# A change to a kernel

A Trainium2 kernel in Tile. Each change is traced through the code before it is run; then its result is given, and at the end why.

## The inputs

From the reference program:

~~~python
D_MODEL = 1024
BATCH = 1
SEQ = 512
DEPTH = 2
CHUNK = 64
N_MIXERS = 2
N_CONV_LAYERS = (DEPTH + 1) // 2
N_SSD_LAYERS = DEPTH // 2
N_MOD = 6
EPS = 1e-6
SC_WIDTH = 3
M_EXPAND = 2
M_D_INNER = M_EXPAND * D_MODEL
M_HEAD_DIM = 64
M_N_HEADS = M_D_INNER // M_HEAD_DIM
M_N_GROUPS = 8
M_HEADS_PER_GROUP = M_N_HEADS // M_N_GROUPS
M_D_STATE = 128
M_CONV_WIDTH = 4
M_CONV_DIM = M_D_INNER + 2 * M_N_GROUPS * M_D_STATE
M_IN_DIM = M_D_INNER + M_CONV_DIM + M_N_HEADS
SSD_CHUNK = CHUNK
D_FF = -(-8 * D_MODEL // (3 * 256)) * 256
DEPTH_2 = 1
HEAD_DIM = 64
A_HEADS = 8
A_KV_HEADS = 2
A_WINDOW = 128
B_HEADS = 8
B_KV_GROUPS = 2
CMP_BLOCK = 32
CMP_STRIDE = 16
CMP_HIDDEN = 256
SLC_BLOCK = 64
SLC_TOPK = 16
NSA_WINDOW = 512
NUM_BUCKETS = 32
MAX_DISTANCE = 128
D_FF_2 = 2816
CONV_WIDTH = 3
Q_BLOCK = 128
NEG = -1e30
BIG = 1e30
A_Q_DIM = A_HEADS * HEAD_DIM
A_KV_DIM = A_KV_HEADS * HEAD_DIM
B_Q_DIM = B_HEADS * HEAD_DIM
B_KV_DIM = B_KV_GROUPS * HEAD_DIM
def setup_inputs(seed=0):
    out = dict(first_inputs(seed))
    for name, value in second_inputs(seed + 1).items():
        if name != "x":
            out[name + "_2"] = value
    return out
def setup_inputs(seed=0):
    import zlib
    import numpy as np
    out = dict(_drawn_inputs(seed))
    spreads = {}
    factors = {'m_conv_b': 7.031,
     'm_d': 3.149,
     'm_norm_g': 8.0,
     'norm_mix_2': 8.0,
     'attn_sinks_2': 64.0,
     'cmp_pos_k_2': 8.0,
     'cmp_pos_v_2': 11.042,
     'norm_ffn_2': 4.268,
     'conv_b_2': 8.0}
    for name, (base, spread) in spreads.items():
        noise = np.random.default_rng([zlib.crc32(name.encode()), seed]).standard_normal(out[name].shape)
        drawn = base * np.exp(spread * noise) if base else spread * noise
        out[name] = __import__('jax').numpy.asarray(drawn.astype(out[name].dtype))
    for name, factor in factors.items():
        out[name] = (out[name] * factor).astype(out[name].dtype)
    return out
~~~

## The kernel

This version passes the check below. Parts that the changes do not touch are left out, as marked.

~~~python
import math
from contextlib import ExitStack
import numpy as np
import concourse.bass as bass
import concourse.tile as tile
from concourse import mybir
from concourse._compat import with_exitstack
from concourse.masks import make_identity
import concourse._compat as _compat
def _warn_once_fixed(msg, *args, **kwargs):
    pass
_compat.warn_once_per_call_stack = _warn_once_fixed
# ... lines 13 to 22 left out
OP = mybir.AluOpType
PSUM = bass.MemoryType.PSUM
EPS = 1e-6
D = 1024
T = 512
FF = 2816
KD = 8
KF = 22
def dram(ap, off, pat):
    return bass.AP(tensor=ap.tensor, offset=ap.offset + off, ap=pat)
class WeightStream:
    def __init__(self, nc, pool, raw_bufs, split_bufs):
        self.nc, self.pool = nc, pool
        self.rb, self.sb = raw_bufs, split_bufs
        self.items, self.subs = [], []
        self.loaded = self.split = self.used = 0
    def add(self, loads, shape, subs):
        self.items.append({"loads": loads, "shape": shape, "raw": None})
        for s in subs:
            self.subs.append((len(self.items) - 1, s))
    def add_in(self, w, cols, kd=KD, group=128):
        n = sum(c for _, c in cols)
        row = w.shape[-1]
        loads, o = [], 0
        for c0, c in cols:
            loads.append(((slice(None), slice(o, o + c)), dram(w, c0, [[row, 128], [128 * row, kd], [1, c]])))
            o += c
        subs = [(slice(None), slice(j, min(j + group, n))) for j in range(0, n, group)]
        self.add(loads, [kd, n], subs)
    def add_out(self, w, half, k0, nk):
        row = w.shape[-1]
        src = dram(w, k0 * 128 * row + half * 512, [[row, 128], [128 * row, nk], [1, 512]])
        subs = [(slice(j, min(j + 2, nk)), slice(None)) for j in range(0, nk, 2)]
        self.add([((slice(None), slice(None)), src)], [nk, 512], subs)
    def _load(self, upto):
        while self.loaded < min(upto + 1, len(self.items)):
            it = self.items[self.loaded]
            a, b = it["shape"]
            raw = self.pool.tile([128, 2048], F32, name="wraw", bufs=self.rb)
            it["raw"] = raw[:, :a * b].rearrange("p (a b) -> p a b", b=b)
            for (sa, sb), src in it["loads"]:
                self.nc.sync.dma_start(it["raw"][:, sa, sb], src)
            self.loaded += 1
    def _split(self, upto):
        while self.split < min(upto + 1, len(self.subs)):
            i, s = self.subs[self.split]
            self._load(i)
            raw = self.items[i]["raw"][:, s[0], s[1]]
            a, b = raw.shape[1], raw.shape[2]
            h = self.pool.tile([128, 1024], F32R, name="wh", bufs=self.sb)
            l = self.pool.tile([128, 1024], F32R, name="wl", bufs=self.sb)
            h = h[:, :a * b].rearrange("p (a b) -> p a b", b=b)
            l = l[:, :a * b].rearrange("p (a b) -> p a b", b=b)
            self.nc.scalar.activation(h, raw, AF.Copy)
            self.nc.vector.tensor_tensor(l, raw, h.bitcast(F32), OP.subtract)
# ... lines 78 to 90 left out
def kernel_body(ctx: ExitStack, tc: tile.TileContext, I, out, stop=None):
    nc = tc.nc
    pe, act, dve, pool, sync = nc.tensor, nc.scalar, nc.vector, nc.gpsimd, nc.sync
    const = ctx.enter_context(tc.tile_pool(name="const", bufs=1))
    wpool = ctx.enter_context(tc.tile_pool(name="wpool", bufs=3))
    keep = ctx.enter_context(tc.tile_pool(name="keep", bufs=1))
    phase = {}
    dpool = ctx.enter_context(tc.tile_pool(name="dpool", bufs=1, space=bass.MemoryType.DRAM))
    ctx.enter_context(tc.manual_schedule())
    ws = WeightStream(nc, wpool, 2, 4)
    def ps(name="ps"):
        return phase["psum"][1].tile([128, 512], F32, name=name, bufs=phase["banks"][name])
    def open_pool(key, name, **kw):
        st = ExitStack()
        phase[key] = (st, st.enter_context(tc.tile_pool(name=name, bufs=1, **kw)))
    def open_psum(name, **banks):
        if "psum" in phase:
            close_pool("psum")
        phase["banks"] = banks
        open_pool("psum", name, space=PSUM)
    def close_pool(key):
        phase.pop(key)[0].close()
    def work(shape, name, bufs=1, dt=F32):
        return phase["work"][1].tile(shape, dt, name=name, bufs=bufs)
    def hidden():
        return phase["hid"][1].tile([128, T], F32, name="hid", bufs=phase["nhid"])
    def tmp(name="t512", bufs=None, n=512, dt=F32):
        return work([128, n], name, bufs or phase.get("ntmp", 4), dt)
    def col(name="c1", bufs=8, n=1):
        return keep.tile([128, n], F32, name=name, bufs=bufs)
    open_psum("psum0", ps=5, py=2, pf=1)
    ident = const.tile([128, 128], F32, name="ident")
    make_identity(nc, ident)
    ones = const.tile([128, 128], F32, name="ones")
    nc.gpsimd.memset(ones, 1.0)
    def plan():
# ... lines 127 to 130 left out
        for j in range(4):
            for g in (1, 2, 0):
                ws.add_in(I["a_w_in"], [(g * D + j * 256, 256)])
        outw(I["a_w_out"], 8)
        for j in range(0, KF // 2):
            ws.add_in(I["f_w_in"][0], [(j * 256, 256)])
            ws.add_in(I["f_w_in"][0], [(FF + j * 256, 256)])
        outw(I["f_w_out"][0], KF)
# ... lines 139 to 144 left out
        for j in range(0, KF // 2):
            ws.add_in(I["f_w_in"][1], [(j * 256, 256)])
            ws.add_in(I["f_w_in"][1], [(FF + j * 256, 256)])
        outw(I["f_w_out"][1], KF)
        w2 = I["w_in_2"][0]
        def cmp_w1(w, i):
            ws.add([((slice(None), slice(None)), dram(w, i * 512 * 256, [[256, 128], [128 * 256, 4], [1, 256]]))],
# ... lines 152 to 171 left out
        for j in range(0, KF // 2):
            ws.add_in(w2, [(j * 256, 256)])
            ws.add_in(w2, [(FF + j * 256, 256)])
        outw(I["w_ffn_out_2"], KF)
    plan()
    def columns(src, rows, name, where=const):
        dst = where.tile([128, rows], F32, name=name)
        parts = []
        for r0 in range(0, rows, 128):
            n = min(128, rows - r0)
            t = work([128, 128], "tcol", 9)
            pool.dma_start(t[:n], dram(src, r0 * 128, [[128, n], [1, 128]]))
            parts.append((r0, n, t))
        def rest():
            for r0, n, t in parts:
                p = ps()
                pe.transpose(p[:, :n], t[:n], ident[:n, :n])
                dve.tensor_copy(dst[:, r0:r0 + n], p[:, :n])
        return dst, rest
    open_pool("ada", "ada")
    open_pool("work", "w0")
    c_col = const.tile([128, 8], F32, name="c_col")
    t8 = work([8, 128], "t8")
    sync.dma_start(t8, dram(I["c"], 0, [[128, 8], [1, 128]]))
    p0 = ps()
    pe.transpose(p0[:, :8], t8, ident[:8, :8])
    act.activation(c_col, p0[:, :8], AF.Silu)
    mod = dpool.tile([24, 512], F32, name="mod")
# ... lines 200 to 209 stand in the diff
        i, s, k = n // 6, (n // 3) % 2, n % 3
        b, g = ada_tile([128, 512], "yg", 4)[:64], None
        dve.memset(b, 0.0)
        for q in range(2):
            sync.dma_start(b[32 * q:32 * q + 1, :], dram(I["ada_b"], n * D + q * 512, [[512, 1], [1, 512]]))
        if k == 1:
            dve.tensor_scalar(b, b, 1.0, None, op0=OP.add)
        if k:
            g = ada_tile([128, 512], "yg", 4)[:64]
            dve.memset(g, 1.0)
            for q in range(2):
                sync.dma_start(g[32 * q:32 * q + 1, :], dram(I["norm_g"], (4 * i + 2 * s + k - 1) * D + q * 512, [[512, 1], [1, 512]]))
        ada_in[n] = b, g
    def ada_first(n, s, raw):
        if s == 0:
            ada_ps[n] = ps("pf")
# ... lines 226 to 237 stand in the diff
        act.activation(o, p[64:], AF.Copy)
        dve.tensor_tensor(o, o, p[:64], OP.add)
        if g is not None:
# ... lines 241 to 256 stand in the diff
            pe.matmul(p[32 * q:32 * q + 32, :], ones[:, :32], acc[:, 512 * q:512 * q + 512], start=True, stop=True,
                      tile_position=(0, 32 * q))
        o = ada_tile([128, 512], "yg", 4)[:64]
        dve.tensor_tensor(o, p[:64], b, OP.add)
        if g is not None:
            dve.tensor_tensor(o, o, g, OP.mult)
        for q in range(2):
# ... lines 264 to 278 stand in the diff
                if n not in ada_in:
                    ada_begin(n)
                elif not self.todo or self.todo[0][0] != n:
                    ada_end(n)
            if self.todo:
                n, s = self.todo.pop(0)
                ada_step(n, s, self.ready.pop(0))
                self.load()
    def row(name, n):
        t = work([128, D], name)
        pool.dma_start(t, dram(mod[0:1, 0:1], n * D, [[0, 128], [1, D]]))
        return t
    def bcast(name, src, off, n=D):
        t = work([128, n], name)
        pool.dma_start(t, dram(src, off, [[0, 128], [1, n]]))
        return t
    x = []
    saved = dpool.tile([T, D], F32, name="saved")
    def open_x(name, src):
        open_pool("x", name, side="right")
        x[:] = [phase["x"][1].tile([128, D + 1], F32, name=f"x{b}") for b in range(4)]
        for b in range(4):
            pool.memset(x[b][:, D:], 32.0 * math.sqrt(EPS))
            sync.dma_start(x[b][:, :D], dram(src, b * 128 * D, [[D, 128], [1, D]]))
    open_pool("early", "early", side="right")
    early = phase["early"][1]
    mhalf = const.tile([128, 8], F32, name="mhalf")
    pool.memset(mhalf, -0.5)
    def rsqrt(v, n=1):
        y = col(f"r{n}", 4, n)
        pool.tensor_tensor(y, v, mhalf[:, :n], OP.pow)
        return y
    def mean_square(src, n, name="ms"):
        m = col(name, 6)
        junk = work([128, D + 1], "junk", 1, BF16)
        act.activation(junk[:, :n], src, AF.Square, scale=1.0 / 32.0, accum_out=m)
        return m
    class Split:
        def __init__(self):
            self.h = [keep.tile([128, 4, T], F32R, name=f"xh{i}") for i in range(2)]
            self.l = [keep.tile([128, 4, T], F32R, name=f"xl{i}") for i in range(2)]
            self.first = []
        def H(self, kt):
            return self.h[kt // 4][:, kt % 4, :]
# ... lines 323 to 334 stand in the diff
            for i in range(2):
                sl = slice(512 * i, 512 * i + 512)
                dve.tensor_tensor(h[:, sl], x[b][:, sl], A[i], OP.mult)
    def diagonal(r):
        d = work([128, 128], "diag", 2)
        dve.tensor_scalar(d, ident, r, None, op0=OP.mult)
        return d
    def turn(b, diag, B, X, tag):
        h = hx.pop(b)
        r = []
        for i in range(2):
            p = ps(tag)
            for k in range(4):
                kt = 4 * i + k
                o = p[:, k * 128:(k + 1) * 128]
                if B is not None:
                    lhsT, rhs = B(kt)
                    pe.matmul(o, lhsT, rhs, start=True, stop=False)
                pe.matmul(o, h[:, kt * 128:(kt + 1) * 128], diag, start=(B is None), stop=True)
            p3 = p.rearrange("p (k t) -> p k t", k=4)
            act.activation(X.h[i][:, :, b * 128:(b + 1) * 128], p3, AF.Copy)
            r.append(p3)
# ... lines 357 to 361 left out
    def shift_rows(n):
        t = work([8, 128], "shift")
        pool.dma_start(t, dram(mod[0:1, 0:1], n * D, [[128, 8], [1, 128]]))
        return lambda kt: (t, ident[:8, kt:kt + 1].to_broadcast([8, 128]))
    def gemm_in(X, w, p, n=128, nk=KD, o=0):
# ... lines 367 to 381 left out
    class First:
        def __init__(self, X, ns):
            self.X, self.ns, self.w, self.p = X, ns, [], []
        def begin(self, upto):
            while len(self.w) < min(upto, len(self.ns)):
                i = len(self.w)
                self.w.append(ws.get(len(self.ns) - 1 - i))
                self.p.append(ps())
# ... lines 390 to 396 left out
    def gx(X, n=128, tag="ps"):
# ... lines 398 to 401 left out
        return gemm_in(X, ws.get(), ps(tag), n=n)
    TAIL = 4
    class OutHalf:
        def __init__(self, hid, nk, half, bufs=5):
            self.hid, self.nk, self.half, self.bufs = hid, nk, half, bufs
            self.banks = None
            self.tail = TAIL if half else 2
            self.parts, self.W, self.k = {}, {}, 0
        def split(self, k):
            if k < self.nk and k not in self.parts:
                h = work([128, T], "hh", self.bufs, F32R)
                l = work([128, T], "hl", self.bufs, F32R)
                act.activation(h, self.hid[k], AF.Copy)
# ... lines 415 to 418 left out
                self.banks = [ps(t) for t in (("py", "py", "pf", "ps") if self.half else ("ps",) * 4)]
# ... lines 420 to 441 left out
        def run(self, done):
            k0, nk, self.bufs = self.k, self.nk, 5
# ... lines 444 to 455 left out
    def sublayer_out(hid, nk, G, A, B, first=None, gain=None, save=False, begun=None):
        yg, ss, t, r1, ms, dg, tp = {}, {}, {}, {}, {}, {}, {}
        X = Split() if first else None
        F = First(X, first) if first else None
        def half_done(b, bank):
            if gain is not None:
                xb = x[b][:, :512]
                dve.scalar_tensor_tensor(xb, bank, gain, xb, op0=OP.mult, op1=OP.add)
                return
            m = mean_square(bank, 512)
            ss[b] = col("ss", 4)
            pool.tensor_scalar(ss[b], m, EPS, None, op0=OP.add)
            yg[b] = ada_tile([128, 512], "yg", 4)
            dve.tensor_tensor(yg[b], bank, G[:, :512], OP.mult)
        def stats(b, bank):
# ... lines 471 to 474 left out
            t[b] = tmp()
            dve.tensor_tensor(t[b], bank, G[:, 512:], OP.mult)
            v = col("v1", 4)
            pool.tensor_tensor(v, m, ss[b], OP.add)
            r1[b] = rsqrt(v)
        def update(b):
            lo, hi = x[b][:, :512], x[b][:, 512:D]
            if gain is None:
                dve.scalar_tensor_tensor(lo, yg[b], r1[b], lo, op0=OP.mult, op1=OP.add)
            dve.scalar_tensor_tensor(hi, t[b], gain if gain is not None else r1[b], hi, op0=OP.mult, op1=OP.add)
            if save:
                pool.dma_start(saved[b * 128:(b + 1) * 128, :], x[b][:, :D])
            ms[b] = mean_square(x[b], D + 1)
        def normed(b):
            ms[b] = rsqrt(ms[b])
            if first:
                scale_rows(b, [A])
        def tail_done(b, bank):
            if not first:
# ... lines 494 to 500 stand in the diff
            if b > 1:
                tp[b - 2] = turn(b - 2, dg[b - 2], B, X, "ps")
            if b:
                update(b - 1)
            if b > 1:
                low(b - 2, tp[b - 2], X)
            if b:
                normed(b - 1)
            stats(b, bank)
            if b:
                dg[b - 1] = diagonal(ms[b - 1])
            if b == 3:
                ws.prefetch(4)
                update(3)
                normed(3)
                finish_first(X, F, B, dg, tp, lambda: dg.__setitem__(3, diagonal(ms[3])))
        (begun or OutHalf(hid, nk, 0)).run(half_done)
        OutHalf(hid, nk, 1).run(tail_done)
        return X
# ... lines 520 to 531 left out
    def conv(src, taps, bias):
# ... lines 533 to 535 left out
        for d in range(1, n):
            dve.scalar_tensor_tensor(y[:, d:], src[:, :T - d], taps[n - 1 - d], y[:, d:], op0=OP.mult, op1=OP.add)
        return y
    def conv_swiglu(X):
        hid = []
        for j in range(0, KF, 2):
            us = []
            for i in range(2):
                p = gx(X)
                f = j + i
                us.append(conv(p, [cw2[:, 44 * k + f:44 * k + f + 1] for k in range(3)], cb2[:, f:f + 1]))
            for i in range(2):
                p = gx(X)
                f = KF + j + i
# ... lines 550 to 553 left out
                hid.append(h)
        return hid
    def swiglu(X, fill=None):
        hid = []
        for j in range(0, KF, 2):
            g = []
            for _ in range(2):
                p = gx(X)
                t = tmp()
                act.activation(t, p, AF.Silu)
                g.append(t)
            if fill and j:
                fill()
            for i, t in enumerate(g):
                p = gx(X)
                if fill and j:
                    fill()
                h = hidden()
                dve.tensor_tensor(h, t, p, OP.mult)
                hid.append(h)
        return hid
    def ssd(X):
        wp = phase["work"][1]
# ... lines 577 to 584 left out
        pool.dma_start(brow, dram(I["m_dt_bias"], 0, [[0, 128], [1, 32]]))
        pool.dma_start(arow, dram(I["m_a_log"], 0, [[0, 128], [1, 32]]))
        pool.dma_start(drow, dram(I["m_d"], 0, [[0, 128], [1, 32]]))
# ... lines 588 to 591 left out
        pool.dma_start(bias_rep, dram(bias_row[0:1, 0:1], 0, [[0, 128], [384, 16], [1, 384]]))
        p_dt = gx(X, 32)
        dtT = tmp()
        act.activation(dtT[:32], p_dt[:32], AF.Copy)
# ... lines 596 to 599 left out
        def b3(r):
            return r[:, None, :].to_broadcast(S)
        def r3(t):
            return t.rearrange("p (c h) -> p c h", c=4)
        def dt_step():
# ... lines 605 to 607 left out
            dve.tensor_tensor(r3(v), r3(p[:, :128]), b3(brow), OP.add)
# ... lines 609 to 612 left out
            dve.tensor_scalar(q, u, 2.0, None, op0=OP.add)
# ... lines 614 to 617 left out
            for k in (15, 13, 11, 9, 7, 5, 3):
                dve.scalar_tensor_tensor(q, q, 2.0 / k, s2, op0=OP.add, op1=OP.mult)
            dve.scalar_tensor_tensor(q, q, 2.0, s, op0=OP.add, op1=OP.mult)
            dve.scalar_tensor_tensor(dt, v, 0.0, q, op0=OP.max, op1=OP.add)
# ... lines 622 to 631 left out
        def row_step():
# ... lines 633 to 635 left out
            act.activation(csT[:32], pt[:32], AF.Copy)
            pool.dma_start(csd, csT[:32])
            load_cs(0)
        hid = []
# ... lines 640 to 679 left out
        def load_cs(g):
            if g < G:
                csb = st.setdefault(g, {})["csb"] = work([128, R, T], "csb")
                pool.dma_start(csb, dram(csd[0:1, 0:1], 4 * g * T, [[0, 128], [T, R], [1, T]]))
        def part1(g):
# ... lines 685 to 689 left out
            dve.tensor_tensor(mm.rearrange("p (c t) -> p c t", c=4), p.rearrange("p (c t) -> p c t", c=4),
                              upper[:, None, :].to_broadcast([128, 4, 128]), OP.mult)
            dve.tensor_tensor(d["seg"], d["seg"], mm[:, None, :].to_broadcast([128, R, T]), OP.mult)
            dve.tensor_tensor(d["ce"], d["ce"],
                              d["C"][:, None, 128:].to_broadcast([128, R, 384]), OP.mult)
        def turn_b(g):
# ... lines 696 to 700 left out
            act.activation(bt, p[:, :384], AF.Copy)
        def part2(g):
# ... lines 703 to 705 left out
            for j in range(2):
# ... lines 707 to 709 left out
                for dst, sc, n in ((xdt, dt, 4), (xde, dte, 3)):
                    dve.tensor_tensor(dst[:, :n, 128 * j:128 * j + 128].rearrange("p c (h e) -> p c h e", h=2),
                                      p.rearrange("p (c h e) -> p c h e", c=4, h=2)[:, :n],
                                      r3(sc)[:, :n, 4 * g + 2 * j:4 * g + 2 * j + 2, None].to_broadcast([128, n, 2, P]),
                                      OP.mult)
        def part3(g):
# ... lines 716 to 719 left out
            for c in range(3):
                if c != 1:
                    p = ps()
                pp.append(p[:, 256 * (c % 2):256 * (c % 2) + 256])
                pe.matmul(pp[c], d["bt"][:, cut(c)], d["xde"][:, c, :], start=True, stop=True)
            for c in range(3):
# ... lines 726 to 728 left out
                else:
                    dve.tensor_tensor(S1.rearrange("p (h e) -> p h e", h=R),
                                      states[c].rearrange("p (h e) -> p h e", h=R),
                                      r3(dec)[:, c, hs, None].to_broadcast([128, R, P]), OP.mult)
                    dve.tensor_tensor(S1, S1, pp[c], OP.add)
                states.append(S1)
        def part4(g, j):
            d = st[g]
            p = ps("py")
            for e in range(2):
                h = 2 * j + e
                for c in range(4):
                    o = p[64 * e:64 * e + 64, cut(c)]
                    pe.matmul(o, d["xdt"][:, c, 64 * h:64 * h + 64], d["seg"][:, h, cut(c)], start=True, stop=(c == 0),
                              tile_position=(0, 64 * e))
                    if c:
                        pe.matmul(o, d["S"][c][:, 64 * h:64 * h + 64], d["ce"][:, h, cut(c - 1)], start=False, stop=True,
                                  tile_position=(0, 64 * e))
            y = tmp()
            f = 2 * g + j
            dve.scalar_tensor_tensor(y, d[f"x{j}"], dcol[:, f:f + 1], p, op0=OP.mult, op1=OP.add)
# ... lines 750 to 753 left out
        def part5(g):
# ... lines 755 to 759 left out
            v = col("v4", 2, 4)
            dve.tensor_scalar(v, p[:, :4], EPS, None, op0=OP.add)
            d["r"] = rsqrt(v, 4)
        def part6(g):
            d = st.pop(g)
            p = ps("pf" if g == G - 1 else "ps")
            for c in range(4):
                pe.matmul(p[:, cut(c)], d["r"][:, c:c + 1].to_broadcast([128, 128]), ident, start=True, stop=True)
            for j in range(2):
# ... lines 769 to 771 left out
                hid.append(h)
        todo = {}
        def at(n, *fs):
            todo.setdefault(n, []).extend(fs)
# ... lines 776 to 807 left out
        for n in range(6 * G):
            gemm(n)
            for f in todo.pop(n, []):
# ... lines 811 to 821 left out
    def bias_tables():
# ... lines 823 to 828 left out
        sync.dma_start(last, dram(I["rel_bias_table_2"], 31 * 16 + 8, [[0, 32], [1, 8]]))
        yield
        ohr = work([33, 1024], "onehotr", 1, F32R)
        act.activation(ohr, oh[:, :1024], AF.Copy)
# ... lines 833 to 837 left out
        for s0 in range(0, 55, 28):
# ... lines 839 to 844 left out
            l3 = low[:, :8 * n].rearrange("p (s h) -> p s h", h=8)
            dve.tensor_copy(l3, p3[:, 1])
            dve.tensor_tensor(cmp_bias[:, :, s0:s0 + n].rearrange("p h s -> p s h"), p3[:, 0], l3, OP.add)
        for k in range(2):
            p = ps()
            pe.matmul(p[:8, :384], tab[:, 8 * k:8 * k + 8], oh[:, 1024 + 512 * k:1024 + 512 * k + 384], start=True, stop=True)
            r = work([8, 384], "brow8", 2)
            act.activation(r, p[:8, :384], AF.Copy)
            pool.dma_start(bias_row[8 * k:8 * k + 8, :], r)
        yield
    def attention(X):
        att = phase["att"][1]
        yB = att.tile([128, 4, T], F32, name="yB")
        def near_bias(k):
            t = work([128, 8, 256], "bias")
            pool.dma_start(t, dram(bias_rep[0:1, 0:1, 0:1], 127 + 8 * k * 384, [[16 * 384 - 1, 128], [384, 8], [1, 256]]))
            return t
        bias = {"a": near_bias(0)}
        sink = work([128, 8], "sink")
        pool.dma_start(sink, dram(I["attn_sinks_2"], 0, [[0, 128], [1, 8]]))
        nsink = work([128, 8], "nsink")
        pool.tensor_scalar(nsink, sink, -1.0, None, op0=OP.mult)
        zero = work([128, 1], "zero")
        pool.memset(zero, 0.0)
        late = work([128, 1], "late")
        pool.memset(late, 1.0)
        pool.affine_select(late, late, pattern=[[0, 1]], compare_op=OP.is_ge, fill=0.0, base=-31, channel_multiplier=1)
        w2k = work([128, 2, 128], "w2k")
        w2v = work([128, 2, 64], "w2v")
        for e in range(2):
            pool.dma_start(w2k[:, :, 64 * e:64 * e + 64], dram(I["cmp_w2_k_2"], 0, [[64, 128], [64 * 128, 2], [1, 64]]))
        pool.dma_start(w2v, dram(I["cmp_w2_v_2"], 0, [[64, 128], [64 * 128, 2], [1, 64]]))
        val = {}
        def halves(e):
            return slice(64 * e, 64 * e + 64), slice(64 - 64 * e, 128 - 64 * e)
        def q_stack(p, g):
            r = []
            a, b = halves(g)
            for e in range(2):
                t = work([128, T], "qs", 8, F32R)
                o = halves(e)[0]
                act.activation(t[a], p[o], AF.Copy, scale=0.125)
                dve.scalar_tensor_tensor(t[b], p[o], 0.125, t[a].bitcast(F32), op0=OP.mult, op1=OP.subtract)
                r.append(t)
            return r
        def k_stack(p, n):
            l = work([128, T], f"kl{n}", 1, F32R)
            r = []
            for g in range(2):
                h = work([128, T], f"kh{n}", 2, F32R)
                a, b = halves(g)
                act.activation(h[a], p[a], AF.Copy)
                act.activation(h[b], p[a], AF.Copy)
                dve.tensor_tensor(l[a], p[a], h[a].bitcast(F32), OP.subtract)
                r.append((h, l))
# ... lines 900 to 904 left out
        def v_copy(p):
            t = tmp()
            act.activation(t, p, AF.Copy)
            return t
        def v_stack(t, n):
# ... lines 910 to 914 left out
            for g in range(2):
                act.activation(v[:, g, :, :64], q4[:, g], AF.Copy)
                dve.tensor_tensor(v[:, g, :, 64:], q4[:, g], v[:, g, :, :64].bitcast(F32), OP.subtract)
            return v
        def gemm_steps(out, n=128, X=X, nk=KD, w=None, o=0):
# ... lines 920 to 927 left out
            out.append(p)
        class Compress:
            def __init__(self, z, pos, key):
                self.z, self.pos, self.key = z, pos, key
                t = att.tile([128, T], F32, name="ga", bufs=8)
                u = att.tile([128, T], F32, name="ga", bufs=8)
                self.blk, self.u = t[:, :256], t[:, 256:]
                self.h, self.l = u[:, :256].bitcast(F32R), u[:, 256:].bitcast(F32R)
                self.prepare(0)
            def prepare(self, s):
                blk = self.blk.rearrange("p (m g c) -> p m g c", m=4, g=2)
                pool.memset(blk[:, :, :, 31:], 0.0)
                for g in range(2):
                    a = self.z[g][:, 8 * s:8 * s + 8]
                    a = bass.AP(tensor=a.tensor, offset=a.offset, ap=[list(a.ap[0]), [2, 4], [16, 31]])
                    dve.tensor_tensor(blk[:, :, g, :31], a, self.pos[:, 4 * s:4 * s + 4, None].to_broadcast([128, 4, 31]),
                                      OP.add)
                act.activation(self.h, self.blk, AF.Copy)
# ... lines 946 to 961 left out
            def gelu(self, p):
                h, u = self.blk[:64], self.u[:64]
                act.activation(h, p, AF.Copy)
                act.activation(u, p, AF.Square)
                dve.tensor_scalar(u, u, 0.044715, 1.0, op0=OP.mult, op1=OP.add)
                dve.tensor_tensor(u, u, h, OP.mult)
                act.activation(u, u, AF.Tanh, scale=math.sqrt(2 / math.pi))
                dve.scalar_tensor_tensor(h, u, 1.0, h, op0=OP.add, op1=OP.mult)
            def hidden(self):
# ... lines 971 to 974 left out
                act.activation(self.hT, p[:, :128], AF.Copy, scale=0.5)
                later(2, self.out)
            def out(self):
                p, hT = ps(), self.hT
                if self.key == "kc":
# ... lines 980 to 983 left out
                    for g in range(2):
                        h = work([128, 32], f"kch{g}", 1, F32R)
                        c = slice(32 * g, 32 * g + 32)
                        act.activation(h, p[:, c], AF.Copy)
                        dve.tensor_tensor(l[:, c], p[:, c], h.bitcast(F32), OP.subtract)
                        r.append((h, l[:, c]))
# ... lines 990 to 997 left out
                act.activation(vc[:, :, :64], pv, AF.Copy)
# ... lines 999 to 1001 left out
        class Parts:
            def __init__(self, pairs):
                self.pairs = pairs
# ... lines 1005 to 1008 left out
        def fillers():
# ... lines 1010 to 1014 left out
            for key, pos in (("kc", pos_k), ("vc", pos_v)):
# ... lines 1016 to 1018 left out
                for g in range(2):
                    t = att.tile([128, T], F32, name="ga", bufs=8)
                    a = halves(g)[0]
                    act.activation(t[:64], p[a], AF.Copy)
                    dve.tensor_copy(t[64:, :T - 1], p[a, 1:])
                    z.append(t)
                cmp.append(Compress(z, pos, key))
# ... lines 1026 to 1032 left out
            def gate():
# ... lines 1034 to 1036 left out
                def turned():
# ... lines 1038 to 1041 left out
                    dve.tensor_scalar(gates, p[:, :96].rearrange("p (c h b) -> p c b h", c=4, h=8), 1.0, 0.5,
                                      op0=OP.add, op1=OP.mult)
                    val["gates"] = gates
                later(3, turned)
            def queries(g):
                r = []
                for _ in range(2):
# ... lines 1049 to 1058 left out
            for c in cmp:
                for s in range(4):
                    yield c.stage(s)
                    for _ in range(4):
# ... lines 1063 to 1076 left out
            for h in range(2):
                a = []
                for _ in range(4):
                    yield from gemm_steps(b)
                    t = att.tile([128, T], F32, name="ga", bufs=8)
                    act.activation(t, b.pop(), AF.Tanh, scale=0.5)
                    a.append(t)
                for i in range(4):
# ... lines 1085 to 1087 left out
                    dve.scalar_tensor_tensor(a[i], a[i], 1.0, b.pop(), op0=OP.add, op1=OP.mult)
                ga.extend(a)
            for i in range(8):
                yield from gemm_steps(b)
                if i % 2 == 0:
                    t = att.tile([128, 2, T], F32R, name="ya", bufs=4).bitcast(F32)
                act.activation(t[:, i % 2], b.pop(), AF.Tanh, scale=0.5)
                gb.append(t[:, i % 2])
# ... lines 1096 to 1098 left out
        def later(n, f):
            soon.append([n, f])
# ... lines 1101 to 1115 left out
        class Unit:
            def __init__(self, kind, g, qb):
                self.kind, self.g, self.qb = kind, g, qb
                self.nk = {"a": 256 if qb else 128, "c": 32}.get(kind, 128 * (qb + 1))
                self.nb = max(1, self.nk // 128)
                self.per = min(4, 512 // self.nk)
                self.hs = slice(4 * g, 4 * g + 4)
                self.P = [None] * 4
                self.t = {}
                self.banks = 4 // self.per
                self.z = None
            def scores(self, i):
# ... lines 1128 to 1137 left out
                if i == 0:
                    n = self.n = col("m4", 4, 4)
                    self.mf = col("mf", 2, 4) if nk > 256 else None
                n = self.n
                if kind == "c":
# ... lines 1143 to 1150 left out
                    dve.tensor_tensor(P[:, :, :31], p[:, :128].rearrange("p (r c) -> p r c", r=4)[:, :, :31],
                                      cmp_bias[:, self.hs, s0:s0 + 31], OP.add)
                    dve.tensor_reduce(n, P, axis=mybir.AxisListType.X, op=OP.max)
                    dve.tensor_tensor(P, P, n[:, :, None].to_broadcast([128, 4, 32]), OP.subtract)
# ... lines 1155 to 1166 left out
                for r in range(self.per * i, self.per * i + self.per):
                    P = self.P[r] = Pi[:, (r % self.per) * nk:(r % self.per) * nk + nk]
                    o = p[:, (r % self.per) * nk:(r % self.per) * nk + nk]
                    if far:
                        dve.tensor_tensor_reduce(P[:, :far], o[:, :far], zero.to_broadcast([128, far]), scale=-1.0,
                                                 scalar=3e38, op0=OP.add, op1=OP.min, accum_out=self.mf[:, r:r + 1])
                    dve.tensor_tensor_reduce(P[:, far:nk], o[:, far:], bt[:, 4 * g + r, 256 - near:], scale=-1.0,
                                             scalar=self.mf[:, r:r + 1] if far else 3e38, op0=OP.add, op1=OP.min,
                                             accum_out=n[:, r:r + 1])
            def exps(self, i):
                kind, n, nk = self.kind, self.n, self.nk
                if i == 0:
                    self.z = col("z4", 4, 4)
# ... lines 1180 to 1190 left out
                if kind == "a":
                    if i == 0:
                        self.e = col("e4", 3, 4)
# ... lines 1194 to 1196 left out
            def weights(self):
                z, kind = self.z, self.kind
                if kind == "c":
                    dve.tensor_reduce(z, self.P, axis=mybir.AxisListType.X, op=OP.add)
                if kind == "a":
                    dve.tensor_tensor(z, z, self.e, OP.add)
# ... lines 1203 to 1209 left out
                dve.tensor_tensor(d, ident[:, None, :].to_broadcast([128, 4, 128]), z[:, :, None].to_broadcast([128, 4, 128]),
                                  OP.mult)
            def turn(self, c):
# ... lines 1213 to 1219 left out
                act.activation(h[:n], p[:n], AF.Copy)
# ... lines 1221 to 1227 left out
                    Y[0] = ps("py")
# ... lines 1229 to 1235 left out
            def collect(self, Yb):
                g, qb = self.g, self.qb
                t = tmp()
                act.activation(t[:64], Yb[64:], AF.Copy)
                cols = slice(128 * qb, 128 * qb + 128)
                y = work([128, 2, 128], "s") if self.kind == "a" else yB[:, 2 * g:2 * g + 2, cols]
                for e in range(2):
                    dve.tensor_tensor(y[64 * e:64 * e + 64], Yb[:64].rearrange("p (f e t) -> p f e t", f=2, e=2)[:, :, e],
                                      t[:64].rearrange("p (f e t) -> p f e t", f=2, e=2)[:, :, e], OP.add)
                if self.kind == "a":
                    if qb == 0:
                        yA.append([att.tile([128, 2, T], F32R, name="ya", bufs=4) for _ in range(2)])
                    h, l = yA[g]
                    act.activation(h[:, :, cols], y, AF.Copy)
# ... lines 1250 to 1253 left out
        for _ in range(4):
# ... lines 1255 to 1303 left out
        return 6 if i < 14 else 4
    class Split4:
        def __init__(self, y, name):
            self.h = work([128, 4, T], name + "h", 1, F32R)
            self.l = work([128, 4, T], name + "l", 1, F32R)
            act.activation(self.h, y, AF.Copy)
            dve.tensor_tensor(self.l, y, self.h.bitcast(F32), OP.subtract)
        def H(self, kt):
            return self.h[:, kt, :]
        def L(self, kt):
            return self.l[:, kt, :]
    def merge(yB, ga, gb):
        YB = Split4(yB, "yb")
        hid = []
        for k in range(8):
            if k % 2 == 0:
                w = ws.get()
            p = gemm_in(YB, w, ps(), nk=4, o=128 * (k % 2))
            h = hidden()
            dve.scalar_tensor_tensor(h, gb[k], 1.0, p, op0=OP.add, op1=OP.mult)
# ... lines 1324 to 1330 stand in the diff
        columns(I["m_conv_b"], 32, "mconvb", early),
        columns(I["m_norm_g"], 16, "mnorm", early),
        columns(I["conv_w_2"], 132, "cw2"),
        columns(I["conv_b_2"], 44, "cb2"),
        columns(I["cmp_pos_k_2"], 16, "pos_k"),
        columns(I["cmp_pos_v_2"], 16, "pos_v"),
    ]
    aconv, mconv, mconvb, mnorm, cw2, cb2, pos_k, pos_v = (p[0] for p in params)
    bias_row = dpool.tile([16, 384], F32, name="bias_row")
    bias_rep = dpool.tile([128, 16, 384], F32, name="bias_rep")
    cmp_bias = const.tile([128, 8, 55], F32, name="cmp_bias")
    tables = bias_tables()
    next(tables)
# ... lines 1344 to 1350 stand in the diff
    for p in params:
# ... lines 1352 to 1361 stand in the diff
            A = []
            for q in range(2):
                p = ps()
                pe.matmul(p, ones[32 * q:32 * q + 1, :], rows[1][32 * q:32 * q + 1, :], start=True, stop=True)
                A.append(p)
            r0 = [rsqrt(mean_square(x[b], D + 1)) for b in range(4)]
            dg = {b: diagonal(r0[b]) for b in range(2)}
    scale_rows(0, A)
    rows[0] = ada_first_end(0)
    scale_rows(1, A)
    def B(kt):
        q = kt // 4
        return rows[0][32 * q:32 * q + 1, 128 * (kt % 4):128 * (kt % 4) + 128], ones[32 * q:32 * q + 1, :]
    X = Split()
    F = First(X, [128] * 4)
    tp = {}
    for b in range(4):
        if b < 2:
            tp[b] = turn(b, dg[b], B, X, "py")
            low(b, tp[b], X)
# ... lines 1382 to 1395 stand in the diff
        cs = []
        for _ in range(2):
            p = gx(X)
            t = tmp()
            act.activation(t, p, AF.Copy)
            cs.append(t)
        fill_a(k)
        ys = []
        for i in range(2):
            p = gx(X)
            u = tmp()
            dve.tensor_tensor(u, cs[i], p, OP.mult)
            f = j + i
            ys.append(conv(u, [aconv[:, 8 * k + f:8 * k + f + 1] for k in range(3)], 0.0))
        fill_a(k + 1)
        for i in range(2):
            p = gx(X)
            h = hidden()
            dve.tensor_tensor(h, ys[i], p, OP.mult)
            hid.append(h)
        fill_a(k + 2)
    X = sublayer_out(hid, 8, row("rowG", 2), row("rowA", 4), shift_rows(3), [128] * 4)
# ... lines 1418 to 1433 stand in the diff
    hid, begun = ssd(X)
    close_pool("work")
    phase["ntmp"] = 4
    open_pool("work", "w3")
    X = sublayer_out(hid, 16, row("rowG", 8), row("rowA", 10), shift_rows(9), [128] * 4, begun=begun)
    close_pool("work")
    close_pool("hid")
    phase["nhid"] = KF
    open_pool("hid", "h2")
    open_pool("work", "w4")
    hid = swiglu(X)
    X = sublayer_out(hid, KF, row("rowG", 11), bcast("rowA", I["norm_mix_2"], 0), None, [128] * 4, save=True)
    close_pool("work")
    close_pool("hid")
    close_pool("x")
    close_pool("early")
    phase["nhid"] = 8
    open_pool("att", "att")
    phase["ntmp"] = 2
# ... lines 1453 to 1456 left out
    phase["ntmp"] = 4
    open_pool("hid", "h3", side="right")
    open_pool("work", "w8")
    hid = merge(*att)
# ... lines 1461 to 1463 left out
    X = sublayer_out(hid, 8, None, bcast("rowA", I["norm_ffn_2"], 0), None, [128] * 4, gain=0.5)
    close_pool("work")
    close_pool("hid")
    phase["nhid"] = KF
    open_pool("hid", "h4")
    open_pool("work", "w7")
    hid = conv_swiglu(X)
    sublayer_out(hid, KF, None, bcast("rowA", I["norm_final_2"], 0), None, gain=1.0)
# ... lines 1472 to 1475 left out
_INS = ['x', 'c', 'ada_w', 'ada_b', 'norm_g', 'a_w_in', 'a_conv_w', 'a_w_out', 'm_w_in', 'm_conv_w', 'm_conv_b',
# ... lines 1477 to 1515 left out
~~~

## The check

Each version is built for the chip and then run in the instruction-level simulator with its race detector on. The run must end, and the outputs must be finite and agree with the reference within bounds. A version can fail by a data race, a semaphore race, a deadlock, NaN or inf, wrong values, a read of memory that it has not written, or a refusal by the build. The simulator fills memory that was never written with NaN and refuses most reads of bytes that still belong to an earlier tile. Tile gives a tile its slot at its first write; tiles of one tag take their slots in the order in which the code first writes them, while other ready work may be reordered; a deadlock over slots is found when the kernel is built.

## Change 1, to the kernel above

~~~diff
--- before.py
+++ after.py
@@ -200,10 +200,9 @@
     ada_ps, ada_acc = {}, {}
     def ada_tile(shape, name, bufs):
         return phase["ada" if "ada" in phase else "work"][1].tile(shape, F32, name=name, bufs=bufs)
-    def ada_load(n, s, bufs, queue):
-        t = ada_tile([128, 2048], "big", bufs)
-        queue.dma_start(t.rearrange("p (k c) -> p k c", k=2),
-                        dram(I["ada_w"], 2 * s * 128 * 12288 + n * D, [[12288, 128], [128 * 12288, 2], [1, D]]))
+    def ada_load(n, k, queue):
+        t = ada_tile([128, D], "big", phase["nbig"])
+        queue.dma_start(t, dram(I["ada_w"], k * 128 * 12288 + n * D, [[12288, 128], [1, D]]))
         return t
     ada_in = {}
     def ada_begin(n):
@@ -226,12 +225,10 @@
             for q in range(2):
                 pe.matmul(ada_ps[n][32 * q:32 * q + 32, :], ones[32 * q:32 * q + 1, :32], ada_in[n][0][32 * q:32 * q + 1, :],
                           start=True, stop=False, tile_position=(32 * q, 32 * q))
-        for k in range(2):
-            for q in range(2):
-                z = 32 * (2 * k + q)
-                pe.matmul(ada_ps[n][z:z + 32, :], c_col[:, 2 * s + k:2 * s + k + 1].to_broadcast([128, 32]),
-                          raw[:, D * k + 512 * q:D * k + 512 * q + 512], start=(s == 0 and k == 1), stop=(s == 3),
-                          tile_position=(0, z))
+        for q in range(2):
+            z = 32 * (2 * (s % 2) + q)
+            pe.matmul(ada_ps[n][z:z + 32, :], c_col[:, s:s + 1].to_broadcast([128, 32]), raw[:, 512 * q:512 * q + 512],
+                      start=(s == 1), stop=(s >= 6), tile_position=(0, z))
     def ada_first_end(n):
         g, p = ada_in.pop(n)[1], ada_ps.pop(n)
         o = ada_tile([128, 512], "yg", 4)[:64]
@@ -241,16 +238,12 @@
             dve.tensor_tensor(o, o, g, OP.mult)
         return o
     def ada_step(n, s, raw):
+        c = c_col[:, s:s + 1]
         if s == 0:
             ada_acc[n] = ada_tile([128, D], "acc", 1)
-        acc = ada_acc[n]
-        for k in range(2):
-            c = c_col[:, 2 * s + k:2 * s + k + 1]
-            r = raw[:, D * k:D * k + D]
-            if s == 0 and k == 0:
-                dve.tensor_scalar(acc, r, c, None, op0=OP.mult)
-            else:
-                dve.scalar_tensor_tensor(acc, r, c, acc, op0=OP.mult, op1=OP.add)
+            dve.tensor_scalar(ada_acc[n], raw, c, None, op0=OP.mult)
+        else:
+            dve.scalar_tensor_tensor(ada_acc[n], raw, c, ada_acc[n], op0=OP.mult, op1=OP.add)
     def ada_end(n):
         (b, g), acc, p = ada_in.pop(n), ada_acc.pop(n), ps("py")
         for q in range(2):
@@ -264,15 +257,15 @@
             sync.dma_start(mod[2 * n + q:2 * n + q + 1, :], o[32 * q:32 * q + 1, :])
         return o
     class Ada:
-        def __init__(self, rows, bufs):
-            self.todo = [(n, s) for n in rows for s in range(4)]
-            self.bufs, self.ready = bufs, []
-            for _ in range(bufs):
+        def __init__(self, rows):
+            self.todo = [(n, s) for n in rows for s in range(8)]
+            self.ready = []
+            for _ in range(phase["nbig"]):
                 self.load()
         def load(self):
             n = len(self.ready)
             if n < len(self.todo):
-                self.ready.append(ada_load(*self.todo[n], self.bufs, pool))
+                self.ready.append(ada_load(*self.todo[n], pool))
         def step(self):
             if ada_acc:
                 n, = ada_acc
@@ -323,12 +316,8 @@
         def L(self, kt):
             return self.l[kt // 4][:, kt % 4, :]
     hx = {}
-    def hrow(b):
-        if "hrow" not in phase or b % 2 == 0:
-            phase["hrow"] = ada_tile([128, 2 * D], "big", phase["nbig"])
-        return phase["hrow"][:, b % 2 * D:b % 2 * D + D]
     def scale_rows(b, A):
-        h = hx[b] = hrow(b)
+        h = hx[b] = ada_tile([128, D], "big", phase["nbig"])
         if len(A) == 1:
             dve.tensor_tensor(h, x[b][:, :D], A[0], OP.mult)
         else:
@@ -494,7 +483,7 @@
                 stats(b, bank)
                 update(b)
                 normed(b)
-                h = hrow(b)
+                h = ada_tile([128, D], "big", phase["nbig"])
                 dve.scalar_tensor_tensor(h, x[b][:, :D], ms[b], A, op0=OP.mult, op1=OP.mult)
                 sync.dma_start(dram(out, b * 128 * D, [[D, 128], [1, D]]), h)
                 return
@@ -1324,7 +1313,7 @@
             dve.tensor_tensor(h, h, ga[k], OP.add)
             hid.append(h)
         return hid
-    phase["nbig"] = 4
+    phase["nbig"] = 8
     params = [
         columns(I["a_conv_w"], 24, "aconv", early),
         columns(I["m_conv_w"], 128, "mconv", early),
@@ -1344,7 +1333,7 @@
     raws = {}
     for n in (1, 0):
         ada_begin(n)
-        raws[n] = [ada_load(n, s, 4, sync) for s in range(4)] if n else []
+        raws[n] = [ada_load(n, s, sync) for s in range(8)] if n else []
         if n:
             open_x("x0", I["x"])
     next(tables)
@@ -1352,10 +1341,10 @@
         p[1]()
     rows = {}
     for n in (1, 0):
-        for s in range(4):
+        for s in range(8):
             ada_first(n, s, raws[n][s])
             if n:
-                raws[0].append(ada_load(0, s, 4, sync))
+                raws[0].append(ada_load(0, s, sync))
         if n:
             ws._load(ws.rb - 1)
             rows[1] = ada_first_end(1)
@@ -1382,14 +1371,14 @@
             scale_rows(b + 2, A)
             dg[b + 2] = diagonal(r0[b + 2])
     finish_first(X, F, B, dg, tp, lambda: None)
-    ada = Ada((2, 3, 4), 4)
+    ada = Ada((2, 3, 4))
     close_pool("work")
     phase["nhid"] = 8
     open_pool("hid", "h0")
     open_pool("work", "w1")
     hid = []
     def fill_a(k):
-        for _ in range(2 if k == 10 else 1):
+        for _ in range(3 if k == 10 else 2):
             ada.step()
     for j in range(0, 8, 2):
         k = 3 * (j // 2)
@@ -1418,16 +1407,16 @@
     close_pool("work")
     close_pool("hid")
     close_pool("ada")
-    phase.update(nhid=KF, nbig=1)
+    phase.update(nhid=KF, nbig=2)
     open_pool("hid", "h5")
     open_pool("work", "w9")
-    ada = Ada(range(5, 12), 1)
-    hid = swiglu(X, ada.step)
+    ada = Ada(range(5, 12))
+    hid = swiglu(X, lambda: (ada.step(), ada.step()))
     X = sublayer_out(hid, KF, row("rowG", 5), row("rowA", 7), shift_rows(6), [32, 128, 128, 128])
     close_pool("work")
     close_pool("hid")
     phase["nhid"] = 16
-    phase["nbig"] = 1
+    phase["nbig"] = 2
     open_pool("hid", "h1")
     open_pool("work", "w2")
     phase["ntmp"] = 3
~~~

### Trace

1. The hunks, in order.
 - `ada_load`: the tag "big" goes from [128, 2048] to [128, D]. The `bufs` argument gives way to `phase["nbig"]`, and the DRAM source is one 128-row block k.
 - `ada_first`: the inner k loop goes, and s now counts 0..7. It touches the PSUM tag "pf" in quadrants z.
 - `ada_step`: one DVE instruction per call, on the tag "acc".
 - `Ada`: 8 items per row, with the number of initial loads from `nbig`.
 - `hrow` is removed. `scale_rows` and the final output branch take their own "big" tile.
 - `nbig`: 4 becomes 8, and 1 becomes 2 at two places.
 - First rows: `range(8)` for loads and steps.
 - `fill_a`: two steps per call, three at k == 10. `swiglu` receives a lambda of two steps.

2. DRAM addresses. Old item s covered row blocks 2s and 2s+1: offset `2 * s * 128 * 12288 + n * D` with a middle step of 128*12288. The new offset is `k * 128 * 12288 + n * D` with rows of step 12288 and 1024 columns. For k=7, n=11 the last element is row 7*128+127 = 1023, column 11*1024+1023 = 12287, the last one of a 1024 x 12288 matrix. The destination and source are both 128 x 1024. No access leaves the tensor.

3. Does `ada_first` keep the accumulation groups?
 - s=0 first issues the two bias matmuls with `start=True` into partitions 0 and 32. It then issues z=0 and z=32 with `start=(s == 1)` false, so they add to the bias.
 - s=1: z=64 and z=96 with start true. These are other quadrants, and the Trainium skill's PSUM page says that the clearing covers the bank only in the quadrants written, so quadrants 0 and 1 keep their bits.
 - s=2: z=0, 32, accumulating. s=6 and s=7 carry `stop`, one for each quadrant pair. The old code stopped at s==3 for k=0 and 1, which are blocks 6 and 7.
 - The operands: `c_col[:, s:s + 1]` has 8 columns for s 0..7, and `raw[:, 512 * q:512 * q + 512]` ends at 1024, the width of the tile.
 The PE instruction sequence, block by block and q by q, equals the old one, so bank writes follow in the same order. `ada_first_end` still sums p[64:] and p[:64]. The suspicion of a lost partial sum closes on `start=(s == 1)`.

4. "big" slots in the opening phase. `phase["nbig"] = 8` stands before the first `ada_load`.
 - raws[1]: 8 tiles fill slots 0..7 by sync DMA.
 - In the n=1 loop, s=0: the matmuls read raws[1][0], then `raws[0].append(ada_load(0, s, sync))` takes the ninth tile, whose slot needs exactly that read to end. s=4 and s=7 go the same way. raws[0] ends with 8 entries, all read in the n=0 loop.
 - `scale_rows(0, A)` takes tile 17 after that loop, so raws[0][0] has been read in program order. `scale_rows(1)`, then 2 and 3 in the b loop, take tiles 18 to 20.
 - `Ada((2, 3, 4))` then asks for 8 tiles, 21 to 28. The first four replace raws[0][4..7], the last four replace hx[0..3].
 Is the last read of hx[2] and hx[3] before that? The body of `finish_first` is left out, but it stands before `ada = Ada(...)` and is given dg and tp, and `scale_rows` puts both rows into `hx`, which `turn` pops. The printed lines show no reader after it. Each slot wait therefore points back in the program.

5. Does the sync queue close a cycle? Sync holds the raws[1] loads, the bias and gain rows, x, then the raws[0] loads, each waiting for matmuls (1,s). Those need raws[1][s], c_col and ada_in[1], whose loads were all issued on sync earlier. `ws._load` comes after the loads of row 0, as before. No PE instruction of n=1 needs a DMA behind the waiting one, so there is no cycle.

6. `Ada` bookkeeping with rows 2, 3, 4: 24 items. The constructor appends items 0..7. Step 1: `ada_acc` is empty; todo and ready are popped at (2,0); `load` sees len(ready)=7 and loads todo[7], which is (3,0), into the slot just read. Step 2: 2 is in `ada_acc` but not in `ada_in`, so `ada_begin(2)`, then (2,1). Steps 3 to 8: (2,2)..(2,7). Step 9: todo[0][0] is 3, so `ada_end(2)`, then (3,0) writes a new "acc". Step 17 ends row 3, step 24 handles (4,7), and step 25 runs `ada_end(4)`.
 Are there 25 steps? k runs 0..11: 10 calls of two make 20, k=10 adds 3 (23), k=11 adds 2: 25. The last one is the end of row 4, before `row("rowA", 4)` and `shift_rows(3)` read `mod`. The suspicion of a missing tail step closes exactly on `3 if k == 10 else 2`.

7. `ada_step`: s=0 writes all of acc through `tensor_scalar` with scalar `c_col[:, 0:1]`; s=1..7 add. "acc" has one slot; the next row's first write waits for the matmuls of `ada_end`, issued just before it in the same step. No unwritten byte is read, and the order of additions is the old one.

8. The tag "yg" with 4 slots. Row 2: b and g at step 2, o at step 9. Row 3: b alone (3 % 3 = 0), then o. Row 4: b, g, o. A row's b and g are popped in `ada_end` before the next `ada_begin`, so at most three are needed together. rows[0] was last needed as B in `finish_first`, ahead of the Ada steps. All five rows of use finish before `sublayer_out` takes its four yg tiles. No held slot blocks.

9. Second Ada, rows 5 to 11: 56 items, 57 steps. `swiglu` calls fill only when j > 0: j=2..20 is 10 trips, 3 calls each, two steps per call: 60. Step 57 ends row 11; steps 58 to 60 find `ada_acc` and `todo` empty and do nothing. With nbig=2 the constructor loads (5,0) and (5,1). Step 1 reads the first and loads (5,2) into its slot; step 2 reads the second and loads (5,3). The gpsimd load waits for a DVE read issued before it, and that DVE read waits for a load issued earlier on gpsimd. At the last trip nothing remains loaded and unread. `row("rowG", 5)` follows.

10. Are two slots enough for `scale_rows` in `sublayer_out`? b=1: normed(0) takes h0. b=2: turn(0), then normed(1) takes h1. b=3: turn(1), then normed(2) takes h2 in h0's slot, read by turn(0); then normed(3) takes h3 in h1's slot, read by turn(1) earlier in the same call. h2 and h3 stay live into `finish_first`. Two are live at most, which 2 slots hold. nbig is set to 2 before h5 and again before h1, and no printed line lowers it. Lines 1453 to 1456 and 1461 to 1463 are left out and cannot be judged.

11. Final output: each b takes a tile, DVE writes it, sync stores it. b=2 reuses the slot of b=0 and waits for that store, issued earlier. No hazard.

12. Space and names. 8 x 4096 = 4 x 8192 bytes, and 2 x 4096 = 1 x 8192: no growth. `hrow` has no printed use left; `Ada` and `ada_load` are called with the new arguments at every printed place.

13. Weighing. No fault was found. The riskiest access is h3 taking h1's slot under nbig=2, closed by `tp[b - 2] = turn(b - 2, dg[b - 2], B, X, "ps")` ahead of normed(3). Step counts of 25 and 57 are both met, and the arithmetic order is unchanged. The forecast is that the version passes.

Verdict before the run: it passes the check (chance of passing: 93 in 100).

### Result

The version passed the check.

## Why change 1 passed

A near version was refused by the build:

~~~text
ValueError: I-719: Engine Pool is invalid for TensorScalarPtr instruction. Must be DVE. A scalar_tensor_tensor runs only on the Vector engine (DVE), and the compiler refuses the program. Use nc.vector.scalar_tensor_tensor
  line 1400, in kernel_body: fill_a(k)
  line 1391, in fill_a: ada.step()
  line 283, in step: ada_step(n, s, self.ready.pop(0))
  line 250, in ada_step: pool.scalar_tensor_tensor(acc, raw[:, D * k:D * k + D], c[:, k:k + 1],
~~~

From that version to this one (the hunks that bear on the fault; 11 others are left out):

~~~diff
--- before.py
+++ after.py
@@ -242,12 +239,10 @@
         return o
     def ada_step(n, s, raw):
+        c = c_col[:, s:s + 1]
         if s == 0:
             ada_acc[n] = ada_tile([128, D], "acc", 1)
-        acc = ada_acc[n]
-        c = col("cc", 4, 2)
-        act.activation(c, c_col[:, 2 * s:2 * s + 2], AF.Copy)
-        for k in range(2):
-            pool.scalar_tensor_tensor(acc, raw[:, D * k:D * k + D], c[:, k:k + 1],
-                                      acc if s or k else zero.to_broadcast([128, D]), op0=OP.mult, op1=OP.add)
+            dve.tensor_scalar(ada_acc[n], raw, c, None, op0=OP.mult)
+        else:
+            dve.scalar_tensor_tensor(ada_acc[n], raw, c, ada_acc[n], op0=OP.mult, op1=OP.add)
     def ada_end(n):
         (b, g), acc, p = ada_in.pop(n), ada_acc.pop(n), ps("py")
@@ -324,10 +317,6 @@
             return self.l[kt // 4][:, kt % 4, :]
     hx = {}
-    def hrow(b):
-        if "hrow" not in phase or b % 2 == 0:
-            phase["hrow"] = ada_tile([128, 2 * D], "big", phase["nbig"])
-        return phase["hrow"][:, b % 2 * D:b % 2 * D + D]
     def scale_rows(b, A):
-        h = hx[b] = hrow(b)
+        h = hx[b] = ada_tile([128, D], "big", phase["nbig"])
         if len(A) == 1:
             dve.tensor_tensor(h, x[b][:, :D], A[0], OP.mult)
@@ -1417,14 +1408,14 @@
     close_pool("hid")
     close_pool("ada")
-    phase.update(nhid=KF, nbig=1)
+    phase.update(nhid=KF, nbig=2)
     open_pool("hid", "h5")
     open_pool("work", "w9")
-    ada = Ada(range(5, 12), 1)
-    hid = swiglu(X, ada.step)
+    ada = Ada(range(5, 12))
+    hid = swiglu(X, lambda: (ada.step(), ada.step()))
     X = sublayer_out(hid, KF, row("rowG", 5), row("rowA", 7), shift_rows(6), [32, 128, 128, 128])
     close_pool("work")
     close_pool("hid")
     phase["nhid"] = 16
-    phase["nbig"] = 1
+    phase["nbig"] = 2
     open_pool("hid", "h1")
     open_pool("work", "w2")
~~~

The deciding rule comes from the message: a `scalar_tensor_tensor` runs only on the Vector engine, and a program that gives it to Pool is refused. The near version's `ada_step` issued `pool.scalar_tensor_tensor(acc, raw[:, D * k:D * k + D], c[:, k:k + 1],` and the build stopped there, through `fill_a` and `ada.step()`. The passing version issues `dve.tensor_scalar(ada_acc[n], raw, c, None, op0=OP.mult)` at s = 0 and `dve.scalar_tensor_tensor(ada_acc[n], raw, c, ada_acc[n], op0=OP.mult, op1=OP.add)` at s = 1 to 7. The first writes the whole accumulator, so no zero operand is needed.

The change's own weak place is the slots of "big". At b == 3 in `tail_done`, rows 2 and 3 are scaled before `finish_first`, so two tiles of [128, D] are live. `phase.update(nhid=KF, nbig=2)` and the later `phase["nbig"] = 2` hold both, and `tp[b - 2] = turn(b - 2, dg[b - 2], B, X, "ps")` has already read row 1, whose slot row 3 takes. No run with a single [128, D] slot is shown.

On a chip. No chip run of this version is shown, and a pass in the simulator leaves that open.

The trace in hindsight. The forecast was right. Steps 6, 9 and 10 decided it: 24 items need 25 steps and get 25, 56 items need 57 and get 60, and two "big" slots hold the two live rows. Step 7 covers first write and order of the accumulation, and step 1 notes one DVE instruction per call of `ada_step`, the point on which the near version was refused, though neither step asks whether the engine accepts the instruction. Steps 4, 8 and 10 lean on `finish_first`, whose body is left out. The pass settles, for the simulator and the build, the doubts over slots there and over the lines near `attention` that step 10 could not judge.

To carry over. When a per-item load is split into halves, recount the steps, the slots and the rows live together; when an accumulation is moved between engines, check that the engine accepts that instruction, since `scalar_tensor_tensor` is legal on DVE alone.
